# A change to a kernel

A Trainium2 kernel in Tile. Each change is traced through the code before it is run; then its result is given, and at the end why.

## The inputs

From the reference program:

~~~python
D_MODEL = 1024
BATCH = 1
SEQ = 512
DEPTH = 1
ML_HEADS = 4
ML_HEAD_DIM = 128
ML_WIDTH = ML_HEADS * ML_HEAD_DIM
ML_CHUNK = 64
CONV_WIDTH = 4
AT_HEADS = 8
AT_HEAD_DIM = 64
AT_WIDTH = AT_HEADS * AT_HEAD_DIM
MIX_WIDTH = ML_WIDTH + AT_WIDTH
MOBA_BLOCK = 256
MOBA_TOPK = 3
MOBA_QCHUNK = 64
EPS = 1e-6
PROJ_SIZES = (2 * ML_WIDTH, ML_WIDTH, ML_WIDTH, ML_WIDTH, ML_HEADS, ML_HEADS, AT_WIDTH, AT_WIDTH, AT_WIDTH, AT_WIDTH)
PROJ_WIDTH = 4 * ML_WIDTH + ML_WIDTH + 2 * ML_HEADS + 4 * AT_WIDTH
kernel_name = 'hybrid_mlstm_moba_alibi'
_drawn_inputs = setup_inputs
def setup_inputs(seed: int = 0) -> dict:
    key = jax.random.key(seed)
    ks = jax.random.split(key, 12)
    f32 = jnp.float32
    x = jax.random.normal(ks[0], (BATCH, SEQ, D_MODEL), f32)
    norm_w = 1.0 + 0.05 * jax.random.normal(ks[1], (DEPTH, D_MODEL), f32)
    w_in = jax.random.normal(ks[2], (DEPTH, D_MODEL, PROJ_WIDTH), f32) * D_MODEL ** -0.5
    b_igate = 0.1 * jax.random.normal(ks[3], (DEPTH, ML_HEADS), f32)
    b_fgate = jnp.linspace(3.0, 6.0, ML_HEADS, dtype=f32)[None, :] + 0.1 * jax.random.normal(ks[4], (DEPTH, ML_HEADS), f32)
    conv_w = jax.random.normal(ks[5], (DEPTH, CONV_WIDTH, 2 * ML_WIDTH), f32) * CONV_WIDTH ** -0.5
    conv_b = 0.02 * jax.random.normal(ks[6], (DEPTH, 2 * ML_WIDTH), f32)
    mlstm_norm_w = 1.0 + 0.05 * jax.random.normal(ks[7], (DEPTH, ML_WIDTH), f32)
    q_norm_w = 1.0 + 0.05 * jax.random.normal(ks[8], (DEPTH, AT_HEAD_DIM), f32)
    k_norm_w = 1.0 + 0.05 * jax.random.normal(ks[9], (DEPTH, AT_HEAD_DIM), f32)
    w_out = jax.random.normal(ks[10], (DEPTH, MIX_WIDTH, D_MODEL), f32) * MIX_WIDTH ** -0.5
    return {'x': x, 'norm_w': norm_w, 'w_in': w_in, 'b_igate': b_igate, 'b_fgate': b_fgate,
            'conv_w': conv_w, 'conv_b': conv_b, 'mlstm_norm_w': mlstm_norm_w,
            'q_norm_w': q_norm_w, 'k_norm_w': k_norm_w, 'w_out': w_out}
def setup_inputs(seed=0):
    import zlib
    import numpy as np
    out = dict(_drawn_inputs(seed))
    spreads = {}
    factors = {'b_igate': 200.0, 'conv_b': 7.187, 'mlstm_norm_w': 3.007, 'q_norm_w': 8.0, 'k_norm_w': 8.0}
    for name, (base, spread) in spreads.items():
        noise = np.random.default_rng([zlib.crc32(name.encode()), seed]).standard_normal(out[name].shape)
        drawn = base * np.exp(spread * noise) if base else spread * noise
        out[name] = __import__('jax').numpy.asarray(drawn.astype(out[name].dtype))
    for name, factor in factors.items():
        out[name] = (out[name] * factor).astype(out[name].dtype)
    return out
~~~

## The kernel

This version passes the check below.

~~~python
from contextlib import ExitStack
import numpy as np
import concourse.bass as bass
import concourse.tile as tile
from concourse import mybir
from concourse._compat import with_exitstack
from concourse.masks import make_identity
F32 = mybir.dt.float32
F32R = mybir.dt.float32r
AF = mybir.ActivationFunctionType
ALU = mybir.AluOpType
AX = mybir.AxisListType
P = 128
D = 1024
S = 512
NT = S // P
KT = D // P
MLH = 4
ATH = 8
EPS = 1e-6
BIG = 1e30
C_NW, C_CW, C_CB, C_MN, C_QW, C_KW, C_GB = 0, 8, 40, 48, 52, 53, 54
NSMALL = 62
def _chunks():
    r = np.arange
    qk = []
    for h in range(MLH):
        qk.append((r(h * 128, h * 128 + 128), r(512 + h * 128, 512 + h * 128 + 128)))
    return [
        ("zA", np.concatenate([r(2560, 2568), r(2048, 2304)])),
        ("aq", r(2568, 3080)),
        ("ak", r(3080, 3592)),
        ("zB", r(2304, 2560)),
        ("av", r(3592, 4104)),
        ("qk0", np.concatenate([*qk[0], *qk[1]])),
        ("qk1", np.concatenate([*qk[2], *qk[3]])),
        ("mo", r(1536, 2048)),
        ("mv", r(1024, 1536)),
        ("az", r(4104, 4616)),
    ]
SLACK = 150.0
class Engine:
    def __init__(self, plan, eng, rate, fixed):
        self.plan, self.eng, self.rate, self.fixed = plan, eng, rate, fixed
        self.clock, self.table = 0.0, 2
    def __getattr__(self, name):
        fn = getattr(self.eng, name)
        def issue(out, *args, **kw):
            n = 1
            for d in out.shape[1:]:
                n *= d
            cost = n / self.rate + self.fixed
            if name == "activation":
                group = {AF.Exp: 1, AF.Silu: 2, AF.Sigmoid: 3}.get(args[1], self.table)
                if group != self.table:
                    cost += 1300.0
                    self.table = group
            self.clock = max(self.clock, self.plan.now) + cost
            fn(out, *args, **kw)
            return self.clock + SLACK
        return issue
class Plan:
    def __init__(self):
        self.now, self.programs, self.count = 0.0, [], 0
    def add(self, program, rank=5, ready=0.0):
        self.count += 1
        self.programs.append([rank, self.count, program, (ready, None, False)])
        self.programs.sort(key=lambda p: p[:2])
    def run(self, pe_steps=2):
        for p in list(self.programs):
            while True:
                t, cond, pe = p[3]
                if self.now < t or (cond and not cond()) or (pe and pe_steps <= 0):
                    break
                try:
                    r = next(p[2])
                except StopIteration:
                    self.programs.remove(p)
                    break
                pe_steps -= pe
                p[3] = r if isinstance(r, tuple) else (r, None, False)
    def until(self, cond):
        n = 0
        while not cond():
            self.now += 100.0
            self.run()
            n += 1
            assert n < 10000
class Bufs:
    def __init__(self, plan, tiles):
        self.plan, self.free = plan, [[0.0, t] for t in tiles]
    def ok(self, n=1):
        return sum(f <= self.plan.now for f, _ in self.free) >= n
    def get(self):
        self.free.sort(key=lambda f: f[0])
        return self.free.pop(0)[1]
    def put(self, when, *tiles):
        self.free.extend([when, t] for t in tiles)
@with_exitstack
def hybrid_layer(ctx: ExitStack, tc: tile.TileContext, xT, x, w_in, w_out, smalls, out):
    nc = tc.nc
    const = ctx.enter_context(tc.tile_pool(name="const", bufs=1))
    wp = ctx.enter_context(tc.tile_pool(name="wp", bufs=1))
    small = ctx.enter_context(tc.tile_pool(name="small", bufs=2))
    psum = ctx.enter_context(tc.tile_pool(name="psum", bufs=1, space=bass.MemoryType.PSUM))
    ctx.enter_context(tc.manual_schedule())
    plan = Plan()
    act = Engine(plan, nc.scalar, 1.2, 220.0)
    dve = Engine(plan, nc.vector, 0.96, 80.0)
    pool = Engine(plan, nc.gpsimd, 0.3, 100.0)
    def sb(name, shape, dtype=F32):
        return const.tile(shape, dtype, name=name)
    b5 = Bufs(plan, [sb(f"b5_{i}", [P, 1280]) for i in range(6)])
    b2 = Bufs(plan, [sb(f"b2_{i}", [P, S]) for i in range(3)])
    br = Bufs(plan, [sb(f"br_{i}", [P, S], F32R) for i in range(8)])
    banks = Bufs(plan, [psum.tile([P, S], F32, name=f"bank{i}") for i in range(8)])
    KEEP = 3
    def bank_ok():
        return banks.ok(KEEP)
    def pe(t=0.0, cond=None):
        return (t, cond, True)
    def pe_bank(t=0.0):
        return (t, bank_ok, True)
    def when(cond, t=0.0):
        return (t, cond, False)
    def mm(out_, lhsT, rhs, start=True, stop=True):
        n = 1
        for d in rhs.shape[1:]:
            n *= d
        plan.now += n / 2.4 if rhs.dtype == F32R else 4 * max(n, 128) / 2.4
        nc.tensor.matmul(out_, lhsT=lhsT, rhs=rhs, start=start, stop=stop, skip_group_check=True)
    def transpose(out_, in_, idn):
        plan.now += 107.0
        nc.tensor.transpose(out_, in_, idn)
    sm = sb("sm", [P, NSMALL])
    nc.sync.dma_start(sm, smalls)
    pieces = []
    off = 0
    for name, cols in _chunks():
        n = len(cols)
        for kk in range(4):
            pieces.append((name, kk, n, w_in, off))
            off += P * 2 * n
    off = 0
    for half in range(2):
        for kk in range(4):
            pieces.append((f"wo{half}", kk, 512, w_out, off))
            off += P * 2 * 512
    xh = sb("xh", [P, KT, S], F32R)
    xl = sb("xl", [P, KT, S], F32R)
    W = {}
    raws = {}
    nload, nsplit = [0], [0]
    def src_ap(i):
        _, _, n, src, o = pieces[i]
        return bass.AP(tensor=src.tensor, offset=src.offset + o, ap=[[2 * n, P], [1, 2 * n]])
    def pair(t, n):
        return t[:, :2 * n].rearrange("p (k n) -> p k n", k=2)
    def load_w(dst=None):
        i = nload[0]
        if i >= len(pieces) or (dst is None and i - max(nsplit[0], 4) >= 3):
            return
        nload[0] += 1
        if dst is None:
            dst = wp.tile([P, 1024], F32, name="raw", tag="raw", bufs=3)
        n = pieces[i][2]
        nc.sync.dma_start(dst[:, :2 * n], src_ap(i))
        raws[i] = pair(dst, n)
    def g_split(i):
        name, kk, n, _, _ = pieces[i]
        raw = raws.pop(i)
        hi = pair(wp.tile([P, 1024], F32R, name="whi", tag="whi", bufs=6), n)
        lo = pair(wp.tile([P, 1024], F32R, name="wlo", tag="wlo", bufs=6), n)
        t = act.copy(hi, raw)
        yield t
        dve.tensor_tensor(lo, raw, hi.bitcast(F32), op=ALU.subtract)
        W[name, kk] = (hi, lo)
        load_w()
    def split_w():
        i = nsplit[0]
        if i < len(pieces):
            nsplit[0] += 1
            plan.add(g_split(i), rank=1)
    def need_w(name, kk):
        plan.until(lambda: (name, kk) in W)
        return W[name, kk]
    ident = sb("ident", [P, P])
    make_identity(nc, ident)
    mhalf = sb("mhalf", [P, 8])
    nc.gpsimd.memset(mhalf, -0.5)
    dist = sb("dist", [P, S])
    nc.gpsimd.iota(dist, pattern=[[1, S]], base=-384, channel_multiplier=-1,
                   allow_small_or_imprecise_dtypes=True)
    nc.gpsimd.affine_select(out=dist, in_=dist, pattern=[[-1, S]], compare_op=ALU.is_ge, fill=-BIG,
                            base=384, channel_multiplier=1)
    one_col = sb("one_col", [P, 1])
    nc.gpsimd.memset(one_col, 1.0)
    sz = sb("sz", [P, NT, 512])
    tq = sb("tq", [P, NT, 512])
    tk = sb("tk", [P, NT, 512])
    vbuf = sb("vbuf", [P, NT * MLH * 129])
    tv = vbuf[:, :NT * 512].rearrange("p (t n) -> p t n", t=NT)
    mv = vbuf.rearrange("p (t h e) -> p t h e", t=NT, h=MLH)
    cv = [sb(f"cv{i}", [P, 2, 512]) for i in range(2)]
    ot = sb("ot", [P, 4, 512])
    gates = sb("gates", [P, NT, 8])
    rstd = sb("rstd", [P, NT])
    rs2 = sb("rs2", [P, NT])
    rstdb = sb("rstdb", [P, S])
    acol = sb("acol", [P, NT, 4])
    emcol = sb("emcol", [P, NT, 4])
    mrow = sb("mrow", [4, S])
    xps = Bufs(plan, [sb(f"xp{i}", [P, S + 3]) for i in range(2)])
    for _, xp in xps.free:
        nc.gpsimd.memset(xp[:, 0:3], 0.0)
    def cvt(c):
        return cv[c // 2][:, c % 2] if c < 4 else tq[:, c - 4]
    flat = lambda ap: ap.rearrange("p a n -> p (a n)")
    xraw = [flat(tq)[:, 0:1024], flat(tq)[:, 1024:2048], flat(tk)[:, 0:1024], flat(tk)[:, 1024:2048]]
    xtok = [flat(ot)[:, 0:1024], flat(ot)[:, 1024:2048], flat(cv[0]), flat(cv[1])]
    zb = [b5.get() for _ in range(2)]
    def load_x(kk, u):
        nc.sync.dma_start(xraw[kk][:, u * 512:(u + 1) * 512],
                          bass.AP(tensor=xT.tensor, offset=xT.offset + kk * P * 1024 + u * 512,
                                  ap=[[1024, P], [1, 512]]))
    load_x(0, 0)
    load_w(zb[0][:, 0:528])
    load_x(0, 1)
    for kk in range(1, 4):
        load_w(zb[kk // 2][:, (kk % 2) * 528:(kk % 2) * 528 + 528])
        for u in range(2):
            load_x(kk, u)
    for _ in range(3):
        load_w()
    for t in range(NT):
        nc.sync.dma_start(xtok[t], x[t * P:(t + 1) * P, :])
    def split_x(k):
        raw = xraw[k // 2][:, (k % 2) * 512:(k % 2 + 1) * 512]
        nw = sm[:, C_NW + k:C_NW + k + 1]
        act.activation(xh[:, k], raw, AF.Copy, scale=nw)
        dve.scalar_tensor_tensor(xl[:, k], raw, nw, xh[:, k].bitcast(F32), op0=ALU.mult, op1=ALU.subtract)
    for kk in range(4):
        split_x(2 * kk)
        for _ in g_split(kk):
            pass
        nsplit[0] += 1
        split_x(2 * kk + 1)
    b5.put(0.0, *zb)
    act.clock = dve.clock = plan.now
    def mm3(ps, lh, ll, rh, rl, first, last):
        mm(ps, lh, rh, first, False)
        mm(ps, lh, rl, False, False)
        mm(ps, ll, rh, False, last)
    def tok_mm(ps, name, t, k):
        hi, lo = need_w(name, k // 2)
        ts = slice(t * P, (t + 1) * P)
        mm3(ps, xh[:, k, ts], xl[:, k, ts], hi[:, k % 2], lo[:, k % 2], k == 0, k == KT - 1)
    def feat_mm(ps, name, f, k):
        hi, lo = need_w(name, k // 2)
        fs = slice(f * P, (f + 1) * P)
        mm3(ps, hi[:, k % 2, fs], lo[:, k % 2, fs], xh[:, k], xl[:, k], k == 0, k == KT - 1)
    def main_bank():
        plan.until(banks.ok)
        return banks.get()
    def group(g, mul, evac, n=512):
        ps = main_bank()
        for k in range(KT):
            mul(ps[:, :n], k)
            if (g, k) in ((0, 2), (1, 2), (3, 1), (3, 3)):
                split_w()
            plan.run()
        plan.add(evac(ps), rank=0, ready=plan.now + SLACK)
    have = {"q": 0, "k": 0, "v": 0, "conv": 0, "z": 0, "mv": 0, "mo": 0}
    def ev_qk(dst, t, qscale, key):
        def ev(ps):
            yield when(b2.ok)
            sq = b2.get()
            t_ = act.activation(sq, ps, AF.Square)
            yield t_
            st = small.tile([P, 8], F32, name="st", tag="st", bufs=4)
            t_ = dve.tensor_reduce(st, sq.rearrange("p (h d) -> p h d", h=8), axis=AX.X, op=ALU.add)
            t_ += 500.0
            b2.put(t_, sq)
            yield t_
            r = small.tile([P, 8], F32, name="rq", tag="rq", bufs=4)
            pool.tensor_scalar(r, st, rs2[:, t:t + 1], EPS, op0=ALU.mult, op1=ALU.add)
            pool.tensor_tensor(r, r, mhalf, op=ALU.pow)
            yield pool.tensor_scalar(r, r, rstd[:, t:t + 1], qscale, op0=ALU.mult, op1=ALU.mult)
            t_ = dve.tensor_tensor(dst[:, t].rearrange("p (h d) -> p h d", h=8),
                                   ps.rearrange("p (h d) -> p h d", h=8),
                                   r[:, :, None].to_broadcast([P, 8, 64]), op=ALU.mult)
            banks.put(t_, ps)
            yield t_
            have[key] += 1
        return ev
    def ev_scale(dst, t, key, heads=None):
        def ev(ps):
            src = ps if heads is None else ps.rearrange("p (h e) -> p h e", h=heads)
            t_ = act.activation(dst, src, AF.Copy, scale=rstd[:, t:t + 1])
            banks.put(t_, ps)
            yield t_
            have[key] += 1
        return ev
    def ev_conv(c):
        def ev(ps):
            ft = (c // 2) + 4 * (c % 2)
            yield when(xps.ok)
            xp = xps.get()
            t_ = dve.tensor_tensor(xp[:, 3:3 + S], ps, rstdb, op=ALU.mult)
            banks.put(t_, ps)
            yield t_
            y = cvt(c)
            cw = lambda k: sm[:, C_CW + ft * 4 + k:C_CW + ft * 4 + k + 1]
            yield when((lambda: have["A"] == ATH) if c >= 4 else None)
            yield act.activation(y, xp[:, 3:3 + S], AF.Identity, scale=cw(3), bias=sm[:, C_CB + ft:C_CB + ft + 1])
            for k in range(3):
                t_ = dve.scalar_tensor_tensor(y, xp[:, k:k + S], cw(k), y, op0=ALU.mult, op1=ALU.add)
            xps.put(plan.now, xp)
            yield t_
            have["conv"] += 1
        return ev
    def g_rstdb():
        yield pe_bank()
        ps = banks.get()
        for t in range(NT):
            mm(ps[:, t * P:(t + 1) * P], rstd[:, t:t + 1].to_broadcast([P, P]), ident, t == 0, t == NT - 1)
        yield plan.now + SLACK
        banks.put(dve.tensor_copy(rstdb, ps), ps)
    def g_gates():
        for t in range(NT):
            dve.scalar_tensor_tensor(gates[:, t], gates[:, t], rstd[:, t:t + 1], sm[:, C_GB:C_GB + 8],
                                     op0=ALU.mult, op1=ALU.add)
        f = gates[:, :, 4:8]
        g16 = lambda name: small.tile([P, NT, 4], F32, name=name, bufs=1)
        nab, e, z, q, w2, ls = (g16(n) for n in ("nab", "gexp", "gz", "gq", "gw", "gls"))
        yield dve.scalar_tensor_tensor(nab, f, -1.0, f, op0=ALU.mult, op1=ALU.min)
        yield act.activation(e, nab, AF.Exp)
        dve.tensor_scalar(z, e, 2.0, None, op0=ALU.add)
        dve.reciprocal(z, z)
        dve.tensor_tensor(z, z, e, op=ALU.mult)
        dve.tensor_tensor(w2, z, z, op=ALU.mult)
        dve.tensor_scalar(q, w2, 1.0 / 15, None, op0=ALU.mult)
        for c in (13, 11, 9, 7, 5, 3):
            dve.scalar_tensor_tensor(q, q, 1.0 / c, w2, op0=ALU.add, op1=ALU.mult)
        dve.scalar_tensor_tensor(q, q, 1.0, z, op0=ALU.add, op1=ALU.mult)
        dve.tensor_scalar(e, f, 0.0, None, op0=ALU.min)
        t_ = dve.scalar_tensor_tensor(ls, q, -2.0, e, op0=ALU.mult, op1=ALU.add)
        yield when(lambda: b2.ok() and b5.ok())
        fb, stb = b2.get(), b5.get()
        frow, stk = fb[0:4], stb[0:4, :1024].rearrange("p (a n) -> p a n", a=2)
        yield pe_bank(t_)
        pl = banks.get()
        for t in range(NT):
            transpose(pl[0:4, t * P:(t + 1) * P], ls[:, t, :], ident)
        yield plan.now + SLACK
        t_ = dve.tensor_tensor_scan(frow, one_col[0:4, :].to_broadcast([4, S]), pl[0:4, :], 0.0,
                                    op0=ALU.mult, op1=ALU.add)
        banks.put(t_, pl)
        yield pe_bank()
        pi = banks.get()
        for t in range(NT):
            transpose(pi[0:4, t * P:(t + 1) * P], gates[:, t, 0:4], ident)
        yield plan.now + SLACK
        banks.put(dve.tensor_tensor(stk[:, 0], pi[0:4, :], frow, op=ALU.subtract), pi)
        dve.tensor_tensor_scan(mrow, one_col[0:4, :].to_broadcast([4, S]), stk[:, 0], 0.0,
                               op0=ALU.mult, op1=ALU.max)
        t_ = dve.scalar_tensor_tensor(stk[:, 1], frow, -1.0, mrow, op0=ALU.mult, op1=ALU.subtract)
        yield pe_bank(t_)
        pc = banks.get()
        for u in range(2):
            for t in range(NT):
                transpose(pc[:, u * 16 + t * 4:u * 16 + t * 4 + 4], stk[:, u, t * P:(t + 1) * P], ident[0:4, 0:4])
        t_ = plan.now + SLACK
        b2.put(t_, fb)
        b5.put(t_, stb)
        yield t_
        dve.tensor_copy(acol, pc[:, 0:16].rearrange("p (t h) -> p t h", t=NT))
        banks.put(act.activation(emcol, pc[:, 16:32].rearrange("p (t h) -> p t h", t=NT), AF.Exp), pc)
        have["gates"] = 1
    pts = {}
    live = [0]
    have["A"] = have["exp"] = have["at"] = 0
    offs = [0, 128, 384, 768]
    def g_attn(h):
        rank = 5 + h / 100
        hs = slice(h * 64, h * 64 + 64)
        qw, kw = sm[:, C_QW:C_QW + 1], sm[:, C_KW:C_KW + 1]
        yield when(lambda: have["q"] == NT and have["k"] == NT and live[0] < 3 and br.ok(3) and b2.ok()
                   and b5.ok(2) and (h < 2 or h - 2 in pts))
        live[0] += 1
        qs, kh, kl, eh, db, pr = br.get(), br.get(), br.get(), b2.get(), b5.get(), b5.get()
        dq, dk = (db[:, u * 512:u * 512 + 512].rearrange("p (t n) -> p t n", t=NT) for u in range(2))
        tt = []
        for src, dst in ((tq, dq), (tk, dk)):
            tt.append(pool.tensor_copy(dst.rearrange("p t (u n) -> p t u n", u=2),
                                       src[:, :, hs][:, :, None, :].to_broadcast([P, NT, 2, 64])))
        te = pool.tensor_scalar(eh, dist, 2.0 ** -(h + 1), 0.0, op0=ALU.mult, op1=ALU.add)
        mn, sums, rec = (small.tile([P, NT], F32, name=n, tag=n, bufs=4) for n in ("mn", "sums", "rec"))
        done = {"qk": 0, "p": 0, "t": 0}
        at = [0.0]
        def finish(key, t):
            at[0] = max(at[0], t)
            done[key] += 1
        def g_side(src, t0, w, hi, lo, rows):
            yield pe_bank(t0)
            ps = banks.get()
            for t in range(NT):
                transpose(ps[:, t * P:(t + 1) * P], src[:, t], ident)
            yield plan.now + SLACK
            yield act.activation(hi, ps, AF.Copy, scale=w)
            t_ = dve.scalar_tensor_tensor(lo[rows], ps[rows], w[rows], hi[rows].bitcast(F32),
                                          op0=ALU.mult, op1=ALU.subtract)
            banks.put(t_, ps)
            have["A"] += 0.5
            finish("qk", t_)
        def g_tile(i):
            n = P * (i + 1)
            nn = max(n, 256)
            yield pe_bank(max(at[0], te))
            ps = banks.get()
            ts = slice(i * P, (i + 1) * P)
            mm(ps[:, :nn], qs[:, ts], kh[:, :nn], True, False)
            mm(ps[:, :nn], qs[:, ts], kl[:, :nn], False, True)
            yield plan.now + SLACK
            p_ = pr[:, offs[i]:offs[i] + n]
            t_ = dve.tensor_tensor_reduce(p_, ps[:, :n], eh[:, S - n:], scale=-1.0, scalar=BIG,
                                          op0=ALU.add, op1=ALU.min, accum_out=mn[:, i:i + 1])
            banks.put(t_, ps)
            yield t_
            yield act.activation(p_, p_, AF.Exp, scale=-1.0, bias=mn[:, i:i + 1], accum_out=sums[:, i:i + 1])
            have["exp"] += 1
            dve.reciprocal(rec[:, i:i + 1], sums[:, i:i + 1])
            finish("p", dve.tensor_scalar(p_, p_, rec[:, i:i + 1], None, op0=ALU.mult))
        def g_pt(a, blocks, pt):
            yield pe_bank(at[0])
            ps = banks.get()
            n = P * len(blocks)
            for b, (i, j) in enumerate(blocks):
                transpose(ps[:, b * P:(b + 1) * P], pr[:, offs[i] + j * P:offs[i] + (j + 1) * P], ident)
            yield plan.now + SLACK
            t_ = (act.copy, dve.tensor_copy, act.copy)[a](pt[:, 512 * a:512 * a + n], ps[:, :n])
            banks.put(t_, ps)
            finish("t", t_)
        plan.add(g_side(dq, tt[0], qw, qs, qs, slice(64, 128)), rank)
        plan.add(g_side(dk, tt[1], kw, kh, kl, slice(0, 128)), rank)
        yield when(lambda: done["qk"] == 2)
        b5.put(plan.now, db)
        for i in range(NT):
            plan.add(g_tile(i), rank)
        yield when(lambda: done["p"] == NT and b5.ok())
        b2.put(plan.now, eh)
        br.put(plan.now, qs, kh, kl)
        pt = b5.get()
        for a, blocks in enumerate(([(0, 0), (1, 0), (2, 0), (3, 0)],
                                    [(1, 1), (2, 1), (3, 1), (3, 3)],
                                    [(2, 2), (3, 2)])):
            plan.add(g_pt(a, blocks, pt), rank)
        yield when(lambda: done["t"] == 3)
        b5.put(plan.now, pr)
        live[0] -= 1
        pts[h] = (pt, [pt[:, 0:512], pt[:, 512:896], pt[:, 1024:1280], pt[:, 896:1024]], at[0])
        if h % 2 == 0:
            return
        yield when(lambda: h - 1 in pts and have["v"] == NT)
        yield pe_bank(max(pts[h][2], pts[h - 1][2]))
        acc = banks.get()
        for j in range(NT):
            for g in (h - 1, h):
                r0 = 64 * (g % 2)
                mm(acc[r0:r0 + 64, j * P:], tv[:, j, g * 64:g * 64 + 64], pts[g][1][j], j == 0, j == NT - 1)
            plan.now -= 4 * (S - j * P) / 2.4
            if j < NT - 1:
                yield pe()
        b5.put(plan.now, pts[h - 1][0], pts[h][0])
        yield plan.now + SLACK
        banks.put(dve.tensor_copy(ot[:, h // 2], acc), acc)
        have["at"] += 1
    def g_silu():
        yield when(lambda: have["conv"] == 8 and have["exp"] == ATH * NT and have["z"] == 8)
        for t in (cv[0], cv[1], tq):
            yield act.activation(t, t, AF.Silu)
            have["silu"] += 1
        for t in range(NT):
            yield act.activation(sz[:, t], sz[:, t], AF.Silu, scale=rstd[:, t:t + 1])
    def g_sig():
        yield when(lambda: have["mo"] == NT)
        yield act.activation(tk, tk, AF.Sigmoid)
        have["sig"] = 1
    have["silu"] = have["sig"] = have["gates"] = have["mlive"] = have["y"] = 0
    yh, yl = {}, {}
    def put_y(f, src, scale, t_=0.0):
        hi, lo = (br.get(), br.get()) if f < 4 else (xh[:, f - 4], xl[:, f - 4])
        if scale is None:
            yield act.copy(hi, src)
            t_ = dve.tensor_tensor(lo, src, hi.bitcast(F32), op=ALU.subtract)
        else:
            yield act.activation(hi, src, AF.Copy, scale=scale)
            t_ = dve.scalar_tensor_tensor(lo, src, scale, hi.bitcast(F32), op0=ALU.mult, op1=ALU.subtract)
        yh[f], yl[f] = hi, lo
        yield t_
    def g_mlstm(h):
        yield when(lambda: have["gates"] and have["mlive"] < 4 and b5.ok() and len(pts) == ATH)
        have["mlive"] += 1
        wt = b5.get()
        wo = [0, 512, 896, 1152]
        Wt = [wt[:, wo[j]:wo[j] + S - j * P] for j in range(NT)]
        yield pe_bank()
        ps = banks.get()
        mm(ps, ident[0:4, h:h + 1].to_broadcast([4, P]), mrow)
        yield plan.now + SLACK
        for j in range(NT):
            t_ = act.activation(Wt[j], ps[:, j * P:], AF.Exp, scale=-1.0, bias=acol[:, j, h:h + 1])
        banks.put(t_, ps)
        yield t_
        for j in range(NT):
            dg = Wt[j][:, 0:P]
            tw = pool.affine_select(out=dg, in_=dg, pattern=[[1, P]], compare_op=ALU.is_ge, fill=0.0,
                                    base=0, channel_multiplier=-1)
        yield when(lambda: have["silu"] > min(h, 2))
        qT, kT = cvt(2 * h), cvt(2 * h + 1)
        for j in range(NT):
            yield pe_bank()
            ps = banks.get()
            n = S - j * P
            mm(ps[:, :n], kT[:, j * P:(j + 1) * P], qT[:, j * P:])
            yield max(tw, plan.now + SLACK)
            tw = dve.scalar_tensor_tensor(Wt[j], ps[:, :n], 128.0 ** -0.5, Wt[j], op0=ALU.mult, op1=ALU.mult)
            banks.put(tw, ps)
        yield when(lambda: have["mv"] == NT and have["sig"] and b2.ok(), tw)
        gb = b2.get()
        g = gb.rearrange("p (t e) -> p t e", t=NT)
        for pr_ in range(2):
            yield pe_bank()
            acc = banks.get()
            av = acc[:, 0:258].rearrange("p (a e) -> p a e", a=2)
            first = True
            for u in range(2):
                i = 2 * pr_ + u
                if u:
                    yield pe()
                for j in range(i + 1):
                    mm(av[:, u], Wt[j][:, (i - j) * P:(i - j + 1) * P], mv[:, j, h, :], first, u == 1 and j == i)
                    first = False
            yield plan.now + SLACK
            den = small.tile([P, 2], F32, name="den", tag="den", bufs=4)
            dve.tensor_copy(den, av[:, :, 128])
            dve.scalar_tensor_tensor(den, den, -1.0, den, op0=ALU.mult, op1=ALU.max)
            dve.tensor_tensor(den, den, emcol[:, 2 * pr_:2 * pr_ + 2, h], op=ALU.max)
            dve.reciprocal(den, den)
            for u in range(2):
                i = 2 * pr_ + u
                t_ = dve.scalar_tensor_tensor(g[:, i], av[:, u, 0:128], den[:, u:u + 1],
                                              tk[:, i, h * P:(h + 1) * P], op0=ALU.mult, op1=ALU.mult)
            banks.put(t_, acc)
        yield t_
        sq = wt[:, :S]
        yield act.activation(sq, gb, AF.Square)
        st = small.tile([P, NT], F32, name="mst", tag="mst", bufs=4)
        t_ = dve.tensor_reduce(st, sq.rearrange("p (t e) -> p t e", t=NT), axis=AX.X, op=ALU.add)
        b5.put(t_, wt)
        yield t_
        pool.tensor_scalar(st, st, 1.0 / 128, EPS, op0=ALU.mult, op1=ALU.add)
        yield pool.tensor_tensor(st, st, mhalf[:, :NT], op=ALU.pow)
        for i in range(NT):
            t_ = dve.scalar_tensor_tensor(g[:, i], g[:, i], st[:, i:i + 1], sz[:, i, h * P:(h + 1) * P],
                                          op0=ALU.mult, op1=ALU.mult)
        yield pe_bank(t_)
        ps = banks.get()
        for i in range(NT):
            transpose(ps[:, i * P:(i + 1) * P], g[:, i], ident)
        b2.put(plan.now, gb)
        yield plan.now + SLACK
        for t_ in put_y(h, ps, sm[:, C_MN + h:C_MN + h + 1]):
            yield t_
        banks.put(t_, ps)
        have["mlive"] -= 1
        have["y"] += 1
    def ev_z(f):
        z = cv[f // 2][:, f % 2]
        def ev(ps):
            t_ = dve.tensor_tensor(z, ps, rstdb, op=ALU.mult)
            banks.put(t_, ps)
            yield t_
            yield act.activation(z, z, AF.Silu)
            t_ = dve.tensor_tensor(z, z, ot[:, f], op=ALU.mult)
            yield when(lambda: have["proj"], t_)
            for t_ in put_y(4 + f, z, None):
                yield t_
        return ev
    have["proj"] = 0
    ps4 = [banks.get() for _ in range(NT)]
    for kk in range(4):
        for t in range(NT):
            for k in (2 * kk, 2 * kk + 1):
                tok_mm(ps4[t][:, :264], "zA", t, k)
        split_w()
        plan.run()
    def ev_zA(t):
        def ev(ps):
            dve.tensor_copy(gates[:, t], ps[:, 0:8])
            t_ = dve.tensor_copy(sz[:, t, 0:256], ps[:, 8:264])
            banks.put(t_, ps)
            yield t_
            have["z"] += 1
        return ev
    def ev_zB(t):
        def ev(ps):
            t_ = dve.tensor_copy(sz[:, t, 256:512], ps[:, 0:256])
            banks.put(t_, ps)
            yield t_
            have["z"] += 1
        return ev
    def g_stats():
        ss = sb("ss", [P, NT])
        ms = sb("ms", [P, NT])
        for t in range(NT):
            t_ = act.activation(xtok[t], xtok[t], AF.Square, accum_out=ss[:, t:t + 1])
            yield t_
        pool.tensor_scalar(ms, ss, 1.0 / D, EPS, op0=ALU.mult, op1=ALU.add)
        pool.tensor_tensor(rstd, ms, mhalf[:, :NT], op=ALU.pow)
        pool.tensor_tensor(rs2, rstd, rstd, op=ALU.mult)
        t_ = pool.tensor_scalar(rs2, rs2, 1.0 / 64, 0.0, op0=ALU.mult, op1=ALU.add)
        plan.add(g_rstdb(), ready=t_)
        plan.add(g_gates(), ready=t_)
        have["stats"] = 1
        yield t_
    have["stats"] = 0
    for t in range(NT):
        plan.add(ev_zA(t)(ps4[t]), rank=0)
    plan.add(g_stats(), rank=2)
    for h in range(ATH):
        plan.add(g_attn(h), 5 + h / 100)
    plan.add(g_silu())
    plan.add(g_sig())
    for h in range(MLH):
        plan.add(g_mlstm(h))
    def tok_chunk(name, ev, n=512):
        for t in range(NT):
            group(t, lambda ps, k: tok_mm(ps, name, t, k), ev(t), n)
    tok_chunk("aq", lambda t: ev_qk(tq, t, 0.125, "q"))
    tok_chunk("ak", lambda t: ev_qk(tk, t, 1.0, "k"))
    tok_chunk("zB", ev_zB, 256)
    tok_chunk("av", lambda t: ev_scale(tv[:, t], t, "v"))
    for c in range(8):
        group(c % 4, lambda ps, k: feat_mm(ps, f"qk{c // 4}", c % 4, k), ev_conv(c))
    plan.until(lambda: have["A"] == ATH)
    tok_chunk("mo", lambda t: ev_scale(tk[:, t], t, "mo"))
    plan.until(lambda: have["at"] == 4)
    nc.gpsimd.memset(mv[:, :, :, 128:129], 1.0)
    tok_chunk("mv", lambda t: ev_scale(mv[:, t, :, 0:128], t, "mv", MLH))
    plan.until(lambda: have["silu"] == 3)
    for f in range(4):
        group(f, lambda ps, k: feat_mm(ps, "az", f, k), ev_z(f))
    have["proj"] = 1
    def out_mm(ps, half, t, k):
        plan.until(lambda: k in yh)
        hi, lo = need_w(f"wo{half}", k // 2)
        ts = slice(t * P, (t + 1) * P)
        mm3(ps, yh[k][:, ts], yl[k][:, ts], hi[:, k % 2], lo[:, k % 2], k == 0, k == KT - 1)
    xres = []
    plan.until(lambda: have["y"] == MLH)
    for half in range(2):
        r = tk if half else tq
        for t in range(NT):
            nc.sync.dma_start(r[:, t], x[t * P:(t + 1) * P, half * 512:half * 512 + 512])
        xres.append([r[:, t] for t in range(NT)])
    def ev_out(half, t):
        def ev(ps):
            o = xres[half][t]
            t_ = dve.tensor_tensor(o, ps, o, op=ALU.add)
            banks.put(t_, ps)
            nc.sync.dma_start(out[t * P:(t + 1) * P, half * 512:half * 512 + 512], o)
            yield t_
        return ev
    ps4 = [main_bank() for _ in range(NT)]
    for ks in ((0, 1, 2, 3), (4, 5, 6, 7)):
        for t in range(NT):
            for k in ks:
                out_mm(ps4[t], 0, t, k)
                plan.run()
        for _ in range(2):
            split_w()
    for t in range(NT):
        plan.add(ev_out(0, t)(ps4[t]), rank=0, ready=plan.now + SLACK)
    for t in range(NT):
        ps = main_bank()
        for k in range(KT):
            out_mm(ps, 1, t, k)
            plan.run()
        plan.add(ev_out(1, t)(ps), rank=0, ready=plan.now + SLACK)
    plan.until(lambda: not plan.programs)
def kernel(x, norm_w, w_in, b_igate, b_fgate, conv_w, conv_b, mlstm_norm_w, q_norm_w, k_norm_w, w_out):
    import concourse.bacc as bacc
    from concourse.bass_utils import run_bass_kernel_spmd
    x2 = np.ascontiguousarray(np.asarray(x)[0])
    xT = np.ascontiguousarray(x2.T).reshape(4, 2, P, S).transpose(0, 2, 1, 3)
    def pack(w):
        n = w.shape[1]
        return np.ascontiguousarray(w.reshape(4, 2, P, n).transpose(0, 2, 1, 3)).reshape(-1)
    w0 = np.asarray(w_in)[0]
    wi = np.concatenate([pack(w0[:, cols]) for _, cols in _chunks()])
    wo0 = np.asarray(w_out)[0]
    wo = np.concatenate([pack(wo0[:, :512]), pack(wo0[:, 512:])])
    col = lambda a, n: np.asarray(a).reshape(n, P).T
    cw = np.asarray(conv_w)[0].reshape(4, 8, P).transpose(2, 1, 0).reshape(P, 32)
    dup = lambda a: np.concatenate([np.asarray(a)[0]] * 2)[:, None]
    gb = np.tile(np.concatenate([np.asarray(b_igate)[0], np.asarray(b_fgate)[0]])[None], (P, 1))
    smalls = np.concatenate([col(norm_w, 8), cw, col(conv_b, 8), col(mlstm_norm_w, 4),
                             dup(q_norm_w), dup(k_norm_w), gb], axis=1)
    nc = bacc.Bacc("TRN2", target_bir_lowering=False, num_devices=1)
    arrays, args = {}, []
    for name, a in (("xT", xT), ("x", x2), ("w_in", wi), ("w_out", wo), ("smalls", smalls)):
        a = np.ascontiguousarray(a)
        arrays[f"in_{name}_dram"] = a
        args.append(nc.dram_tensor(f"in_{name}_dram", a.shape, mybir.dt.from_np(a.dtype),
                                   kind="ExternalInput").ap())
    args.append(nc.dram_tensor("out_0_dram", (S, D), F32, kind="ExternalOutput").ap())
    with tile.TileContext(nc) as tc:
        hybrid_layer(tc, *args)
    r = run_bass_kernel_spmd(nc, [arrays], core_ids=[0])
    return r.results[0]["out_0_dram"][None]
~~~

## The check

Each version is built for the chip and then run in the instruction-level simulator with its race detector on. The run must end, and the outputs must be finite and agree with the reference within bounds. A version can fail by a data race, a semaphore race, a deadlock, NaN or inf, wrong values, a read of memory that it has not written, or a refusal by the build. The simulator fills memory that was never written with NaN and refuses most reads of bytes that still belong to an earlier tile. Tile gives a tile its slot at its first write; tiles of one tag take their slots in the order in which the code first writes them, while other ready work may be reordered; a deadlock over slots is found when the kernel is built. The race detector takes semaphore waits and drains, with what follows from them, as order. Queue order serves between TensorE's matmuls and transposes, except in the row-tile case below; on another engine it does not order a compute instruction's write after an earlier compute instruction's read, whatever the distance. It also counts as data races, when nothing orders them, two engines on one PSUM bank and 32-partition quadrant, reads included; two matmuls from different row tiles of one tiling mode into one bank and quadrant; and two Pool instructions in which different Q7 cores both read or both write the same 16 partitions, the cores being counted from each operand's start partition. A wait on an engine's compute instruction covers its earlier compute instructions. Most reads of SBUF or PSUM bytes last written under another tensor's name are refused, padding included.

## Change 1, to the kernel above

~~~diff
--- before.py
+++ after.py
@@ -42,7 +42,7 @@
 class Engine:
     def __init__(self, plan, eng, rate, fixed):
         self.plan, self.eng, self.rate, self.fixed = plan, eng, rate, fixed
-        self.clock, self.table = 0.0, 2
+        self.clock, self.table = 0.0, 1
     def __getattr__(self, name):
         fn = getattr(self.eng, name)
         def issue(out, *args, **kw):
@@ -134,6 +134,15 @@
         nc.tensor.transpose(out_, in_, idn)
     sm = sb("sm", [P, NSMALL])
     nc.sync.dma_start(sm, smalls)
+    zero = sb("zero", [P, S], mybir.dt.bfloat16)
+    nc.vector.memset(zero, 0.0)
+    warm = sb("warm", [P, 1])
+    nc.vector.memset(warm, 0.0)
+    nc.scalar.activation(warm, warm, AF.Exp)
+    wb = banks.get()
+    for _ in range(9):
+        nc.tensor.matmul(wb, lhsT=zero[:, 0:P], rhs=zero, start=True, stop=True)
+    banks.put(0.0, wb)
     pieces = []
     off = 0
     for name, cols in _chunks():
@@ -166,13 +175,12 @@
         n = pieces[i][2]
         nc.sync.dma_start(dst[:, :2 * n], src_ap(i))
         raws[i] = pair(dst, n)
-    def g_split(i):
+    def g_split(i, copy=act.copy):
         name, kk, n, _, _ = pieces[i]
         raw = raws.pop(i)
         hi = pair(wp.tile([P, 1024], F32R, name="whi", tag="whi", bufs=6), n)
         lo = pair(wp.tile([P, 1024], F32R, name="wlo", tag="wlo", bufs=6), n)
-        t = act.copy(hi, raw)
-        yield t
+        yield copy(hi, raw)
         dve.tensor_tensor(lo, raw, hi.bitcast(F32), op=ALU.subtract)
         W[name, kk] = (hi, lo)
         load_w()
@@ -209,7 +217,12 @@
     rstdb = sb("rstdb", [P, S])
     acol = sb("acol", [P, NT, 4])
     emcol = sb("emcol", [P, NT, 4])
-    mrow = sb("mrow", [4, S])
+    mrow2 = sb("mrow2", [36, S], F32R)
+    nc.gpsimd.memset(mrow2.bitcast(F32), 0.0)
+    sel = sb("sel", [36, MLH, P], F32R)
+    for h in range(MLH):
+        nc.vector.tensor_tensor(sel[:, h], ident[0:36, h:h + 1].to_broadcast([36, P]),
+                                ident[0:36, 32 + h:33 + h].to_broadcast([36, P]), op=ALU.add)
     xps = Bufs(plan, [sb(f"xp{i}", [P, S + 3]) for i in range(2)])
     for _, xp in xps.free:
         nc.gpsimd.memset(xp[:, 0:3], 0.0)
@@ -241,12 +254,12 @@
         dve.scalar_tensor_tensor(xl[:, k], raw, nw, xh[:, k].bitcast(F32), op0=ALU.mult, op1=ALU.subtract)
     for kk in range(4):
         split_x(2 * kk)
-        for _ in g_split(kk):
+        for _ in g_split(kk, dve.tensor_copy):
             pass
         nsplit[0] += 1
         split_x(2 * kk + 1)
     b5.put(0.0, *zb)
-    act.clock = dve.clock = plan.now
+    plan.now = act.clock = dve.clock = 5500.0
     def mm3(ps, lh, ll, rh, rl, first, last):
         mm(ps, lh, rh, first, False)
         mm(ps, lh, rl, False, False)
@@ -281,7 +294,7 @@
             t_ = dve.tensor_reduce(st, sq.rearrange("p (h d) -> p h d", h=8), axis=AX.X, op=ALU.add)
             t_ += 500.0
             b2.put(t_, sq)
-            yield t_
+            yield when(lambda: have["stats"], t_)
             r = small.tile([P, 8], F32, name="rq", tag="rq", bufs=4)
             pool.tensor_scalar(r, st, rs2[:, t:t + 1], EPS, op0=ALU.mult, op1=ALU.add)
             pool.tensor_tensor(r, r, mhalf, op=ALU.pow)
@@ -344,10 +357,13 @@
             dve.scalar_tensor_tensor(q, q, 1.0 / c, w2, op0=ALU.add, op1=ALU.mult)
         dve.scalar_tensor_tensor(q, q, 1.0, z, op0=ALU.add, op1=ALU.mult)
         dve.tensor_scalar(e, f, 0.0, None, op0=ALU.min)
-        t_ = dve.scalar_tensor_tensor(ls, q, -2.0, e, op0=ALU.mult, op1=ALU.add)
+        t_ = dve.scalar_tensor_tensor(ls, q, -2.0, e, op0=ALU.mult, op1=ALU.add) + 2000.0
         yield when(lambda: b2.ok() and b5.ok())
         fb, stb = b2.get(), b5.get()
         frow, stk = fb[0:4], stb[0:4, :1024].rearrange("p (a n) -> p a n", a=2)
+        yield when(b2.ok)
+        mb = b2.get()
+        mrow = mb[0:4]
         yield pe_bank(t_)
         pl = banks.get()
         for t in range(NT):
@@ -364,55 +380,84 @@
         banks.put(dve.tensor_tensor(stk[:, 0], pi[0:4, :], frow, op=ALU.subtract), pi)
         dve.tensor_tensor_scan(mrow, one_col[0:4, :].to_broadcast([4, S]), stk[:, 0], 0.0,
                                op0=ALU.mult, op1=ALU.max)
-        t_ = dve.scalar_tensor_tensor(stk[:, 1], frow, -1.0, mrow, op0=ALU.mult, op1=ALU.subtract)
+        t_ = dve.scalar_tensor_tensor(stk[:, 1], frow, -1.0, mrow, op0=ALU.mult, op1=ALU.subtract) + 2000.0
+        act.copy(mrow2[0:4], mrow)
+        dve.tensor_tensor(mrow2[32:36], mrow, mrow2[0:4].bitcast(F32), op=ALU.subtract)
         yield pe_bank(t_)
         pc = banks.get()
         for u in range(2):
             for t in range(NT):
                 transpose(pc[:, u * 16 + t * 4:u * 16 + t * 4 + 4], stk[:, u, t * P:(t + 1) * P], ident[0:4, 0:4])
         t_ = plan.now + SLACK
-        b2.put(t_, fb)
+        b2.put(t_, fb, mb)
         b5.put(t_, stb)
         yield t_
         dve.tensor_copy(acol, pc[:, 0:16].rearrange("p (t h) -> p t h", t=NT))
         banks.put(act.activation(emcol, pc[:, 16:32].rearrange("p (t h) -> p t h", t=NT), AF.Exp), pc)
         have["gates"] = 1
     pts = {}
-    live = [0]
     have["A"] = have["exp"] = have["at"] = 0
     offs = [0, 128, 384, 768]
-    def g_attn(h):
-        rank = 5 + h / 100
-        hs = slice(h * 64, h * 64 + 64)
+    def g_pair(p):
+        rank = 5 + p / 100
+        yield when(lambda: have["q"] == NT and have["k"] == NT and br.ok(6) and (p < 2 or 2 * p - 3 in pts))
+        qs, kh, kl = ([br.get() for _ in range(2)] for _ in range(3))
         qw, kw = sm[:, C_QW:C_QW + 1], sm[:, C_KW:C_KW + 1]
-        yield when(lambda: have["q"] == NT and have["k"] == NT and live[0] < 3 and br.ok(3) and b2.ok()
-                   and b5.ok(2) and (h < 2 or h - 2 in pts))
-        live[0] += 1
-        qs, kh, kl, eh, db, pr = br.get(), br.get(), br.get(), b2.get(), b5.get(), b5.get()
-        dq, dk = (db[:, u * 512:u * 512 + 512].rearrange("p (t n) -> p t n", t=NT) for u in range(2))
-        tt = []
-        for src, dst in ((tq, dq), (tk, dk)):
-            tt.append(pool.tensor_copy(dst.rearrange("p t (u n) -> p t u n", u=2),
-                                       src[:, :, hs][:, :, None, :].to_broadcast([P, NT, 2, 64])))
+        mine, other = (slice(0, 64), slice(64, 128)), (slice(64, 128), slice(0, 64))
+        done = []
+        def turn(src):
+            ps = banks.get()
+            for t in range(NT):
+                transpose(ps[:, t * P:(t + 1) * P], src[:, t, p * P:(p + 1) * P], ident)
+            have["A"] += 1
+            return ps
+        def g_q():
+            yield pe_bank()
+            ps = turn(tq)
+            yield plan.now + SLACK
+            for u in range(2):
+                r = mine[u]
+                t_ = act.activation(qs[u][r], ps[r], AF.Copy, scale=qw[r])
+            yield t_
+            for u in range(2):
+                r = mine[u]
+                t_ = dve.scalar_tensor_tensor(qs[u][other[u]], ps[r], qw[r], qs[u][r].bitcast(F32),
+                                              op0=ALU.mult, op1=ALU.subtract)
+            banks.put(t_, ps)
+            done.append(t_)
+        def g_k():
+            yield pe_bank()
+            ps = turn(tk)
+            yield plan.now + SLACK
+            for u in range(2):
+                r = mine[u]
+                t_ = act.activation(kh[u][r], ps[r], AF.Copy, scale=kw[r])
+            yield t_
+            for u in range(2):
+                r = mine[u]
+                act.activation(kh[u][other[u]], ps[r], AF.Copy, scale=kw[r])
+                dve.scalar_tensor_tensor(kl[u][r], ps[r], kw[r], kh[u][r].bitcast(F32),
+                                         op0=ALU.mult, op1=ALU.subtract)
+                t_ = dve.tensor_copy(kl[u][other[u]], kl[u][r].bitcast(F32))
+            t_ = max(t_, act.clock + SLACK)
+            banks.put(t_, ps)
+            done.append(t_)
+        plan.add(g_q(), rank)
+        plan.add(g_k(), rank)
+        yield when(lambda: len(done) == 2)
+        for u in range(2):
+            plan.add(g_attn(2 * p + u, qs[u], kh[u], kl[u], max(done)), rank + u / 200)
+    def g_attn(h, qs, kh, kl, t0):
+        rank = 5 + h / 200
+        yield when(lambda: b2.ok() and b5.ok() and (h < 2 or h - 2 in pts))
+        eh, pr = b2.get(), b5.get()
         te = pool.tensor_scalar(eh, dist, 2.0 ** -(h + 1), 0.0, op0=ALU.mult, op1=ALU.add)
         mn, sums, rec = (small.tile([P, NT], F32, name=n, tag=n, bufs=4) for n in ("mn", "sums", "rec"))
-        done = {"qk": 0, "p": 0, "t": 0}
-        at = [0.0]
+        done = {"p": 0, "t": 0}
+        at = [t0]
         def finish(key, t):
             at[0] = max(at[0], t)
             done[key] += 1
-        def g_side(src, t0, w, hi, lo, rows):
-            yield pe_bank(t0)
-            ps = banks.get()
-            for t in range(NT):
-                transpose(ps[:, t * P:(t + 1) * P], src[:, t], ident)
-            yield plan.now + SLACK
-            yield act.activation(hi, ps, AF.Copy, scale=w)
-            t_ = dve.scalar_tensor_tensor(lo[rows], ps[rows], w[rows], hi[rows].bitcast(F32),
-                                          op0=ALU.mult, op1=ALU.subtract)
-            banks.put(t_, ps)
-            have["A"] += 0.5
-            finish("qk", t_)
         def g_tile(i):
             n = P * (i + 1)
             nn = max(n, 256)
@@ -441,10 +486,6 @@
             t_ = (act.copy, dve.tensor_copy, act.copy)[a](pt[:, 512 * a:512 * a + n], ps[:, :n])
             banks.put(t_, ps)
             finish("t", t_)
-        plan.add(g_side(dq, tt[0], qw, qs, qs, slice(64, 128)), rank)
-        plan.add(g_side(dk, tt[1], kw, kh, kl, slice(0, 128)), rank)
-        yield when(lambda: done["qk"] == 2)
-        b5.put(plan.now, db)
         for i in range(NT):
             plan.add(g_tile(i), rank)
         yield when(lambda: done["p"] == NT and b5.ok())
@@ -457,7 +498,6 @@
             plan.add(g_pt(a, blocks, pt), rank)
         yield when(lambda: done["t"] == 3)
         b5.put(plan.now, pr)
-        live[0] -= 1
         pts[h] = (pt, [pt[:, 0:512], pt[:, 512:896], pt[:, 1024:1280], pt[:, 896:1024]], at[0])
         if h % 2 == 0:
             return
@@ -506,7 +546,7 @@
         Wt = [wt[:, wo[j]:wo[j] + S - j * P] for j in range(NT)]
         yield pe_bank()
         ps = banks.get()
-        mm(ps, ident[0:4, h:h + 1].to_broadcast([4, P]), mrow)
+        mm(ps, sel[:, h], mrow2)
         yield plan.now + SLACK
         for j in range(NT):
             t_ = act.activation(Wt[j], ps[:, j * P:], AF.Exp, scale=-1.0, bias=acol[:, j, h:h + 1])
@@ -627,9 +667,9 @@
     have["stats"] = 0
     for t in range(NT):
         plan.add(ev_zA(t)(ps4[t]), rank=0)
-    plan.add(g_stats(), rank=2)
-    for h in range(ATH):
-        plan.add(g_attn(h), 5 + h / 100)
+    plan.add(g_stats(), rank=2, ready=22000.0)
+    for p in range(ATH // 2):
+        plan.add(g_pair(p), 5 + p / 100)
     plan.add(g_silu())
     plan.add(g_sig())
     for h in range(MLH):
@@ -652,11 +692,12 @@
     for f in range(4):
         group(f, lambda ps, k: feat_mm(ps, "az", f, k), ev_z(f))
     have["proj"] = 1
-    def out_mm(ps, half, t, k):
+    def out_mm(ps, half, t, k, c0=0, c1=512):
         plan.until(lambda: k in yh)
         hi, lo = need_w(f"wo{half}", k // 2)
         ts = slice(t * P, (t + 1) * P)
-        mm3(ps, yh[k][:, ts], yl[k][:, ts], hi[:, k % 2], lo[:, k % 2], k == 0, k == KT - 1)
+        mm3(ps[:, :c1 - c0], yh[k][:, ts], yl[k][:, ts], hi[:, k % 2, c0:c1], lo[:, k % 2, c0:c1],
+            k == 0, k == KT - 1)
     xres = []
     plan.until(lambda: have["y"] == MLH)
     for half in range(2):
@@ -664,12 +705,12 @@
         for t in range(NT):
             nc.sync.dma_start(r[:, t], x[t * P:(t + 1) * P, half * 512:half * 512 + 512])
         xres.append([r[:, t] for t in range(NT)])
-    def ev_out(half, t):
+    def ev_out(half, t, c0=0, c1=512):
         def ev(ps):
-            o = xres[half][t]
-            t_ = dve.tensor_tensor(o, ps, o, op=ALU.add)
-            banks.put(t_, ps)
-            nc.sync.dma_start(out[t * P:(t + 1) * P, half * 512:half * 512 + 512], o)
+            o = xres[half][t][:, c0:c1]
+            t_ = dve.tensor_tensor(o, ps[:, :c1 - c0], o, op=ALU.add)
+            banks.put(t_, ps)
+            nc.sync.dma_start(out[t * P:(t + 1) * P, half * 512 + c0:half * 512 + c1], o)
             yield t_
         return ev
     ps4 = [main_bank() for _ in range(NT)]
@@ -683,11 +724,13 @@
     for t in range(NT):
         plan.add(ev_out(0, t)(ps4[t]), rank=0, ready=plan.now + SLACK)
     for t in range(NT):
-        ps = main_bank()
-        for k in range(KT):
-            out_mm(ps, 1, t, k)
-            plan.run()
-        plan.add(ev_out(1, t)(ps), rank=0, ready=plan.now + SLACK)
+        cols = ((0, 512),) if t < NT - 1 else ((0, 256), (256, 512))
+        for c0, c1 in cols:
+            ps = main_bank()
+            for k in range(KT):
+                out_mm(ps, 1, t, k, c0, c1)
+                plan.run()
+            plan.add(ev_out(1, t, c0, c1)(ps), rank=0, ready=plan.now + SLACK)
     plan.until(lambda: not plan.programs)
 def kernel(x, norm_w, w_in, b_igate, b_fgate, conv_w, conv_b, mlstm_norm_w, q_norm_w, k_norm_w, w_out):
     import concourse.bacc as bacc
~~~

### Trace

1. The hunks, in order:
   - Engine: starting activation table 2 → 1, a cost-model number.
   - Warm-up: `zero` [128,512] bf16, `warm` [128,1], an Exp, nine matmuls into one bank.
   - `g_split`: the copy engine becomes a parameter; the first four splits use `dve.tensor_copy`.
   - `mrow` becomes `mrow2` [36,512] F32R plus `sel` [36,4,128] F32R.
   - Planner clock starts at 5500.
   - `ev_qk` waits on `have["stats"]`.
   - `g_gates`: delays, `mb` from `b2`, hi/lo rows of `mrow2`.
   - Attention: `g_pair` replaces the per-head copies and `g_side`; `live` is removed.
   - mLSTM broadcast through `sel`.
   - `g_stats` at 22000; four pairs planned.
   - The last output tile is split into two 256-column pieces.

2. Space, in bytes per partition. Large tiles before: `b5` 30720, `b2` 6144, `br` 16384, `xh`+`xl` 32768, `dist` 2048, `sz`/`tq`/`tk` 24576, `vbuf` 8256, `cv` 8192, `ot` 8192, `rstdb` 2048, `mrow` 2048, `xp` 4120, raw 12288, whi+wlo 49152: 206936. `sm`, `ident` and the little columns bring 208052, the small pool 928, padding to 32 about 492: 209472. Added: `zero` 1024, `warm` 32, `sel` 2048; `mrow2` costs what `mrow` cost. The new total is 212576. The Trainium skill's SBUF page gives about 208 KiB usable, which is 212992. It fits with a few hundred bytes left, which is narrow.

3. Warm-up. `nc.vector.memset(zero, 0.0)` precedes the matmuls and writes all bytes read. `wb` is full width, 512 fp32, one bank. Nine TensorE writes to it keep queue order; no row-tile change. `banks.put(0.0, wb)` returns it at the list's end, and its next user starts a group with `start=True`. `warm` is memset before the Exp. Closed.

4. `copy(hi, raw)` with `dve.tensor_copy`: F32 in, F32R out, DVE on SBUF. `lo` then subtracts the stored `hi`, so any rounding difference is recovered. Load and whi/wlo slot order is untouched: zA takes four of six, aq0 and aq1 the other two, and aq2 reuses zA0 after its matmuls have been issued.

5. `mrow2`: who writes rows 4..31? `nc.gpsimd.memset(mrow2.bitcast(F32), 0.0)` covers all 36 rows under the same tile. Rows 0..3 come from `act.copy(mrow2[0:4], mrow)`, rows 32..35 from the DVE subtraction, whose SBUF inputs both start at partition 0. `sel[:, h]` is 1 at rows h and 32+h, 0 elsewhere, so `mm(ps, sel[:, h], mrow2)` gives hi+lo of row h on 128 partitions. K=36, both operands F32R. Does zeroing through an F32 view offend a build check on F32R producers? No printed line decides that, and the Trainium skill does not say.

6. `mb` from `b2`. Three tiles: can `g_gates`, holding `fb` and waiting for another, lock with the heads? A pair takes six of eight `br` tiles and the next needs `br.ok(6)`, so both heads must have released theirs; each releases `eh` in that same step. At most two `eh` plus `fb` are out, and the heads do not need a further `b2`. They finish and free one. `ev_qk` returns `sq` before its new wait.

7. The `b5` count without `live`. Worst: pts 0..3 hold four, heads 4 and 5 hold two `pr`, and `pt` finds none. Head 1's continuation waits only for `have["v"]` and banks, then `b5.put(plan.now, pts[h - 1][0], pts[h][0])`. The av chunk in the main stream needs no `b5`. With `stb` also out: pt0, pt1, pr2, pr3, stb make five, one is free for pt2, pr2 returns, and pt3 follows. No cycle.

8. The stats wait. `ev_qk` holds an `st` tile, four slots, until the pool read is issued, and a bank until the DVE multiply after it. Could a fifth `st` be written before the first is read? zA takes 4·8·3·264/2.4 = 10560 ns from 5500, ending near 16060. Each aq group takes about 5120: ends near 21200, 26300, 31400. `g_stats` starts at 22000, four squares of about 1073 plus 150, so it is done near 27000 to 30000 with splits between. Two or three `st` tiles are out by then. `rstd` and `rs2` are written before `have["stats"] = 1`. `rstdb`, `ev_scale` and `ev_conv` come tens of microseconds later.

9. Banks in the same window: even if aq and ak held all eight, `plan.until` advances the clock and `g_stats` uses no bank. `xtok` lies in `ot` and `cv`, written again only by the attention accumulation and the convolution, both much later.

10. `turn`: transposing `src[:, t, p*128:(p+1)*128]` puts head 2p on rows 0..63 and 2p+1 on 64..127. For u=0, `qs` rows 0..63 are hi and 64..127 lo; for u=1 swapped. `kh` holds hi in both halves: `r` first, then `kh[u][other[u]]` by ACT. `kl[u][r]` is the remainder, copied to the other half. `qs·kh + qs·kl` = (qhi+qlo)(khi+klo), complete. All 128 rows are written before `done.append`. Inputs and scalar pointers share start partition 0 or 64; only the output moves half.

11. In `g_k`, ACT and DVE both read bank `ps`. The PSUM page counts read against read as a collision. Both reads name the same PSUM tile, and Tile orders any pair of accesses by two engines to one bank within a tensor, so they are serialised. `banks.put(t_, ps)` also counts `act.clock`.

12. `have["A"]`: two turns per pair, four pairs, total 8 = ATH. The increment follows the transposes that read `tq`/`tk`, now directly from them, so the convolution's write to `tq` and the mo write to `tk` come later in the code and get their waits. Pair 3 needs head 3 in `pts`; parked `ev_conv` programs hold at most two banks. Closed.

13. The output split: t=3 of half 1 runs columns 0..255 and 256..511 in separate banks, each with its own k=0 start. `ev_out` adds and stores `half*512+c0` to `half*512+c1`; the two stores are disjoint and complete.

14. Weighing. No fault was found. The riskiest new access is the paired PSUM read in `g_k`, closed by Tile's same-bank ordering on tile `ps`; next come the few hundred bytes of space and the F32 view of the F32R zeroing, both build matters. The forecast is a pass.

Verdict before the run: it passes the check (chance of passing: 77 in 100).

### Result

The version passed the check.

## Why change 1 passed

A near version read memory that it had not written, or went out of bounds:

~~~text
RuntimeError: Attempt to read data for sbuf tensor rs2_135 (id: 41) accessed memory that's uninitialized
~~~

From that version to this one:

~~~diff
--- before.py
+++ after.py
@@ -295,5 +295,5 @@
             t_ += 500.0
             b2.put(t_, sq)
-            yield t_
+            yield when(lambda: have["stats"], t_)
             r = small.tile([P, 8], F32, name="rq", tag="rq", bufs=4)
             pool.tensor_scalar(r, st, rs2[:, t:t + 1], EPS, op0=ALU.mult, op1=ALU.add)
~~~

The easiest place to break is the delayed `plan.add(g_stats(), rank=2, ready=22000.0)`. The planner issues instructions in its own modelled time, so a program that runs early is also traced early. The first aq group ends near 21180 (5500 + 10560 + 5120). Its square and reduction, with the added 500, make the `rs2` read due near 23800, counting that `plan.run()` comes once per 640 there. `g_stats` needs four squares of about 1073 plus 150 from 22000, so it writes `rs2` no earlier than about 26900. These times are hand estimates, not run.

`yield when(lambda: have["stats"], t_)` holds the program back until `g_stats` has issued the `rstd` and `rs2` writes and then set `have["stats"] = 1`. From there Tile orders the read after the write.

The near version has only `yield t_`. It issues `pool.tensor_scalar(r, st, rs2[:, t:t + 1], EPS, ...)` ahead of any write, and the message names `rs2_135` as uninitialized. The rule, from the check and the message, is that a read of unwritten bytes by a compute instruction such as this `pool.tensor_scalar` is refused; Tile cannot order a read after a write that the code has not issued yet. Later `rstd` readers, such as `ev_scale`, have no such wait of their own; their groups follow the eight `ev_qk` groups, which together would hold all eight banks until the flag is set.

On a chip. No chip run of this version is shown, and a pass in the simulator leaves that open.

The trace in hindsight. The forecast was right. Step 8 decided it: it set the group ends against the end of `g_stats` and noted that "`rstd` and `rs2` are written before `have["stats"] = 1`". It asked mainly about `st` slots, and step 14 ranked the `g_k` PSUM read above this risk.

Step 8 counts too high in "Two or three `st` tiles are out by then": by 27000 to 30000 only the groups ending near 21180 and 26300 can have one, so one or two; the third ends near 31420. The closure of the four slots stands. Step 8 is also false where it puts `rstdb` tens of microseconds later: `g_stats` itself adds `g_rstdb()`, ready at `t_`, so that `rstd` read follows within about a microsecond, but after the write is issued. The "only" in step 9 leaves out `g_silu` and `ev_z`, which write `cv` later still.

The space sum recounts to 212576, with a few hundred bytes left. The result settles the two build doubts, space and the F32 view of the F32R zeroing. Step 5 left the latter open as undecided by printed lines.

To carry over. When a change delays a producer in a hand-planned issue order, work out the planned time of each consumer's first read and check that a flag set after the producer's writes holds back every reader that could come earlier.
